# A change to a kernel

A Trainium2 kernel in raw Bass. Each change is traced through the code before it is run; then its result is given, and at the end why.

## The inputs

From the reference program:

~~~python
D_MODEL = 1024
BATCH = 1
SEQ = 512
DEPTH = 1
CHUNK = 64
N_MEM = 256
EPS = 1e-6
NEG_INF = -1e30
N_NORMS = 6
BRANCH_DIM = D_MODEL // 2
N_BRANCH = 3
HEAD_DIM = 64
A_Q_HEADS = BRANCH_DIM // HEAD_DIM
A_KV_HEADS = 2
A_GROUP = A_Q_HEADS // A_KV_HEADS
A_Q_DIM = A_Q_HEADS * HEAD_DIM
A_KV_DIM = A_KV_HEADS * HEAD_DIM
WINDOW = 128
WINDOW_CHUNKS = WINDOW // CHUNK
ATT_BLOCK = 128
SGU_CHUNK = 128
SGU_GROUPS = 4
SGU_DIM = BRANCH_DIM
SGU_GROUP_DIM = SGU_DIM // SGU_GROUPS
POOL_WINDOWS = (2, 4, 8, 16)
POOL_GROUPS = 4
POOL_DIM = BRANCH_DIM
POOL_GROUP_DIM = POOL_DIM // POOL_GROUPS
IN_SIZES = (A_Q_DIM, A_KV_DIM, A_KV_DIM, SGU_DIM, SGU_DIM, POOL_DIM, N_BRANCH * D_MODEL)
IN_DIM = A_Q_DIM + 2 * A_KV_DIM + 2 * SGU_DIM + POOL_DIM + N_BRANCH * D_MODEL
MEM_HEADS = 4
MEM_HEAD_DIM = 128
MEM_DIM = MEM_HEADS * MEM_HEAD_DIM
D_FF = 4 * D_MODEL
MLA_HEADS = 8
MLA_Q_RANK = 384
MLA_KV_RANK = 256
MLA_NOPE_DIM = 64
MLA_ROPE_DIM = 32
MLA_V_DIM = 64
FOX_HEADS = 8
def setup_inputs(seed=0):
    out = dict(first_inputs(seed))
    for name, value in second_inputs(seed + 1).items():
        if name != "x":
            out[name + "_2"] = value
    return out
def setup_inputs(seed=0):
    import zlib
    import numpy as np
    out = dict(_drawn_inputs(seed))
    spreads = {}
    factors = {'attn_sinks': 8.0,
     'b_ada_2': 8.0,
     'norm1_g_2': 8.0,
     'mla_qa_g_2': 8.0,
     'mla_kva_g_2': 8.0,
     'w_uq_2': 4.902,
     'mla_q_g_2': 8.0,
     'mla_k_g_2': 8.0,
     'fox_q_g_2': 8.0,
     'fox_k_g_2': 8.0,
     'b_f_2': 4.184,
     'norm2_g_2': 8.0}
    for name, (base, spread) in spreads.items():
        noise = np.random.default_rng([zlib.crc32(name.encode()), seed]).standard_normal(out[name].shape)
        drawn = base * np.exp(spread * noise) if base else spread * noise
        out[name] = __import__('jax').numpy.asarray(drawn.astype(out[name].dtype))
    for name, factor in factors.items():
        out[name] = (out[name] * factor).astype(out[name].dtype)
    return out
~~~

## The kernel

This version passes the check below. Parts that the changes do not touch are left out, as marked.

~~~python
import math
from contextlib import ExitStack
import numpy as np
import concourse.bass as bass
from concourse import mybir
F32 = mybir.dt.float32
U32 = mybir.dt.uint32
I32 = mybir.dt.int32
ALU = mybir.AluOpType
ACT = mybir.ActivationFunctionType
AX_X = mybir.AxisListType.X
P = 128
# ... lines 13 to 21 left out
FAR = 1e30
# ... lines 23 to 121 left out
for _h in range(HALVES):
    for _name, _n in OUTS:
# ... lines 124 to 126 left out
        _at += _n if _h else _n - EARLY_OUTS.get(_name, 0)
# ... lines 128 to 130 left out
for _h in range(HALVES):
    for _name, _n in (("x0", 4), ("mem", 4), ("z1", 8), ("x1", 4), ("z2", 8), ("x2", 4), ("z3", 8), ("x3", 4), ("latent", 5), ("next", 8)):
        if _h and _name in ("x0", "mem", "next"):
# ... lines 134 to 137 left out
ADDED[0, "x0"], ADDED[0, "mem"] = 1, 2
# ... lines 139 to 143 left out
    return (2 if h == 0 else 4 * h + 4 if h < HEADS - 1 else 4 * h + 2) + t
STAGES = ("norm0", "sgu", "qkv", "band", "sp", "branch0", "branch1", "branch2", "out", "norm1", "q_mem", "mem", "o_mem",
          "norm2", "up", "down", "norm3", "cq", "lat", "fox_qk", "turn", "mla", "fturn", "fox", "o2", "h2", "pq", "end")
MAGIC = 12582912.0
TWO_PI_A = 6.28125
TWO_PI_B = 0.0019350051879882812
TWO_PI_C = 2 * math.pi - TWO_PI_A - TWO_PI_B
class Steps:
    def __init__(self, eng, own):
        self.eng, self.own, self.count = eng, own, {}
    def __call__(self, ins, sem=None):
        sem = self.own if sem is None else sem
        n = self.count.get(sem.name, 0) + 1
        self.count[sem.name] = n
        ins.then_inc(sem, 1)
        self.eng.wait_ge(sem, n)
class Pace:
    HEAD, BOTH, TAIL, BEHIND = 2.6, 3.6, 1.9, 6.0
    def __init__(self):
        self.mark, self.lin = {}, []
    def at(self, hf, stage, part=0.0):
        a = self.mark[hf, stage]
        b = self.mark[hf, STAGES[STAGES.index(stage) + 1]] if stage != "end" else a
        return a + part * (b - a)
    def dot(self, n):
        if n >= HALF_ROWS:
            return math.inf
        first = self.mark[0, "pq"] + 12.0
        return first + self.HEAD * min(n, V_LAG) + self.BOTH * max(n - V_LAG, 0)
    def batch(self, b):
        i = N_CG * b + N_CG - 1
        if i >= HALF_ROWS - V_HELD:
            return math.inf
        last = HALF_ROWS - 1 - V_LAG
        return self.dot(V_LAG + min(i, last)) + max(i - last, 0) * self.TAIL + self.BEHIND
# ... lines 179 to 187 stand in the diff
def attention_plan():
    plan = {}
    u = g = r = 0
    ro_prev = None
    for hf in range(HALVES):
        for kind, heads in (("band", 8), ("mem", 4), ("mla", 8), ("fox", 8)):
            units = []
            for tl in range(TH):
                t = TH * hf + tl
                for h in range(heads):
                    if kind == "band":
                        blocks = [tl, tl + 1] if t else [1]
                    elif kind == "mem":
                        blocks = [0, 1]
                    else:
                        blocks = list(range(t + 1))
                    units.append(dict(u=u, g=g, t=t, tl=tl, hf=hf, h=h, blocks=blocks, last=h == heads - 1))
                    u += 1
                g += 1
            n = len(units)
            ends = {}
            for i in range(n + 6):
                if 2 <= i <= n + 1:
                    units[i - 2]["r"] = r
                    r += 1
                if 3 <= i <= n + 2 and units[i - 3]["last"]:
                    ends[i + 2] = units[i - 3]
                if i in ends:
                    ends[i]["ro"], ends[i]["ro_prev"] = r, ro_prev
                    ro_prev = r
                    r += 1
            plan[hf, kind] = dict(units=units, heads=heads, dv=512 // heads, end=u, ends=ends)
    return plan
def build(nc, T, out):
    plan = attention_plan()
    pace = Pace()
    with ExitStack() as ctx:
# ... lines 225 to 320 left out
        at = [0]
        def sm(n):
            at[0] += n
            return small[:, at[0] - n:at[0]]
# ... lines 325 to 386 left out
        def _(sp):
# ... lines 388 to 398 left out
            for hf in range(HALVES):
# ... lines 400 to 402 left out
                else:
# ... lines 404 to 420 left out
                    mla = plan[1, "mla"]["units"]
                    for h in range(HEADS):
                        sp.wait_ge(S["s_ready"], mla[HEADS + h]["u"] + 1)
                        sp.dma_start(kT[0:FQK, h, 0:W], fkT_d[:, h, :]).then_inc(S["fox_back"], 16)
                    sp.wait_ge(S["av_done"], plan[1, "mla"]["end"])
                    sp.dma_start(v_mla[:, 0:TH, :], v_fox_d).then_inc(S["vfox_back"], 16)
                sp.wait_ge(S["av_done"], plan[hf, "fox"]["end"])
# ... lines 428 to 450 left out
        def _(gp):
# ... lines 452 to 476 left out
            def gather_u(n):
# ... lines 478 to 482 left out
                    gp.wait_ge(S["rows_saved"], 16)
                if n >= U_BUFS:
                    before = before_in_slot(n, U_BUFS, U_MORE, U_WIDE)
                    if before is not None:
                        gp.wait_ge(S["u_used"], before + 1)
                    else:
                        gp.wait_ge(S["lin_evacuated"], LIN[1]["end"])
                gather(u_buf, T["peer_u"], u_slot(n)[0], idx[:, t % 2, j:j + 1], u_landed)
            def gather_v(n):
                k, col = n // PAIR, n % PAIR // TOPK * TOPK + group_of(n)
                if n % PAIR == 0:
                    gp.wait_ge(S["idxT_ready"], k + 1)
                if n >= V_BUFS:
                    before = before_in_slot(n, V_BUFS, V_MORE, V_WIDE)
                    if before is not None:
                        gp.wait_ge(S["v_used"], before // N_CG + 1)
                    else:
                        gp.wait_ge(S["lin_evacuated"], LIN[1]["end"])
                gather(v_buf, T["peer_v"], v_slot(n)[0], idx_v[:, k % 4, col:col + 1], v_landed)
            for hf in range(HALVES):
                n0 = hf * HALF_ROWS
                for m in range(HALF_ROWS):
                    gather_u(n0 + m)
                    for first, lag, count in ((n0 - V_HELD, HELD_FROM, V_HELD if hf else 0), (n0, V_LAG, HALF_ROWS)):
                        i = m - lag
                        if 0 <= i < count and i % N_CG == N_CG - 1:
                            for s in range(N_CG):
                                gather_v(first + i - (N_CG - 1) + s)
                for n in range(HALF_ROWS - V_LAG, HALF_ROWS - (0 if hf else V_HELD)):
                    gather_v(n0 + n)
        @block.tensor
        def _(pe):
            chunk = [0]
            release = [0]
            lin = [0]
            clock = [0.0]
# ... lines 519 to 528 stand in the diff
            def mmw(o, lhsT, rhs, **kw):
                ins = pe.matmul(o, lhsT, rhs, **kw)
                if release[0]:
                    ins.then_inc(S["w_used"], release[0])
                    release[0] = 0
                return ins
            def take():
                c = chunk[0]
                chunk[0] += 1
                pe.wait_ge(w_landed[c % RING], 16 * (c // RING + 1))
                return ring[:, c % RING, :]
            def bank():
                n = lin[0] - 3
                if n > 0:
                    pe.wait_ge(S["lin_evacuated"], n)
                lin[0] += 1
                return psum[(lin[0] - 1) % 4]
            def results(ins, n=1):
                ins.then_inc(S["lin_ready"], n)
                pace.lin += [clock[0]] * n
            def linear_fm(src, n_chunks, kb=KB, first_wait=None):
                for c in range(n_chunks):
                    w = take()
                    for m in range(KB // kb):
                        b = bank()
                        for k in range(kb):
                            if first_wait is not None and c == 0 and m == 0:
                                first_wait(k)
                            last = mmw(b[:, 0:W], w[:, (m * kb + k) * P:(m * kb + k + 1) * P], src[:, k, :],
                                       start=k == 0, stop=k == kb - 1)
                        results(last)
                    release[0] += 1
                    tick(3.55)
            def tok_chunks(banks, src, c0, c1, n_chunks, width, kb=KB, first_wait=None):
                for c in range(c0, c1):
                    w = take()
                    for kk in range(kb // n_chunks):
                        k = c * (kb // n_chunks) + kk
                        if first_wait is not None:
# ... lines 568 to 572 left out
                    tick(3.55)
# ... lines 574 to 579 left out
            def sums_of_added(hf, name, b=None):
                b = bank() if b is None else b
# ... lines 582 to 590 left out
            def sums(nb, first=0, sq=sqT, b=None, each=1):
                b = bank() if b is None else b
                for k in range(nb):
                    if k % each == 0:
# ... lines 595 to 600 left out
            def spread(may_fill=False, r=rstd):
                norms[0] += 1
                if may_fill:
                    fill()
# ... lines 605 to 608 left out
            def norm(hf, name):
                sums_of_added(hf, name)
                spread(True)
                clock[0] += 6.0
                fill()
# ... lines 614 to 657 left out
                            last = mmw(early_bank[t][:, :], hT[:, k, t * P:(t + 1) * P], w[:, kk * 512:(kk + 1) * 512],
                                       start=k == 0, stop=k == KB - 1)
                            if k == KB - 1:
                                last.then_inc(S["early_ready"], 1)
                            if t == TH - 1 and kk == 1:
                                release[0] += 1
                            done += 1
                            yield done
            def o2_early():
                done = 0
                pe.wait_ge(S["early_evacuated"], FOX_K_EARLY + TH)
                for half, tiles in ((0, range(TH)), (1, range(1))):
                    for c in range(2):
                        w = take()
                        for kk in range(2):
                            for t in tiles:
                                k = 2 * c + kk
                                mmw(o2_bank[half][t], oT[:, k, t * P:(t + 1) * P], w[:, kk * 512:(kk + 1) * 512],
                                    start=k == 0, stop=False)
                                if kk == 1 and t == tiles[-1]:
                                    release[0] += 1
                                done += 1
                                yield done
            def attend(hf, kind, each, q_of, k_of, v_of, early=None, total=0, steps=1):
                early_done = 0
                units, dv, ends = plan[hf, kind]["units"], plan[hf, kind]["dv"], plan[hf, kind]["ends"]
                n = len(units)
                pe.wait_ge(S["lin_evacuated"], lin[0])
                def turned_room(r):
                    if r >= 2:
                        pe.wait_ge(S["pt_copied"], r - 1)
                for i in range(n + 6):
                    if i < n:
                        x = units[i]
                        u = x["u"]
                        if u >= 2:
# ... lines 694 to 701 stand in the diff
                        pe.wait_ge(S["p_ready"], u + 1)
                        turned_room(x["r"])
                        for j in range(len(x["blocks"])):
                            last = pe.transpose(pt_bank[x["r"] % 2][:, j * P:(j + 1) * P], probs[:, u % 3, j * P:(j + 1) * P], ident)
                        last.then_inc(S["pt_ready"], 1)
                    if 3 <= i <= n + 2:
                        x = units[i - 3]
                        u, g = x["u"], x["g"]
                        pe.wait_ge(S["pt_copied"], x["r"] + 1)
                        if x["h"] == 0 and g >= 1:
                            pe.wait_ge(S["o_normed"], g)
                        for j, kb_ in enumerate(x["blocks"]):
                            last = mm(o_bank[:, x["h"] * dv:(x["h"] + 1) * dv], probsT[:, u % 2, j * P:(j + 1) * P],
                                      v_of(x, kb_), start=j == 0, stop=j == len(x["blocks"]) - 1)
                        last.then_inc(S["av_done"], 1)
                    if i in ends:
                        x = ends[i]
                        pe.wait_ge(S["o_normed"], x["g"] + 1)
                        turned_room(x["ro"])
                        for j in range(4):
                            last = pe.transpose(pt_bank[x["ro"] % 2][:, j * P:(j + 1) * P], o_tok[:, j * P:(j + 1) * P], ident)
# ... lines 723 to 729 stand in the diff
                if k >= 1:
                    pe.wait_ge(S["wide_ready"], PH * k)
                for h in range(PH):
                    last = mm(turn_bank[:, h * TOPK:(h + 1) * TOPK], placed_e[:, h * P:(h + 1) * P], cst[:, CST["group"]],
                              start=True, stop=True)
                last.then_inc(S["idx_turned"], 1)
            def turn_w(k):
                pe.wait_ge(S["w_ready"], k + 1)
                pe.wait_ge(S["idxT_ready"], k + 1)
                for h in range(PH):
                    last = pe.transpose(turn_bank[:, (h + 1) * P:(h + 2) * P], placed_w[:, h * P:(h + 1) * P], ident)
                last.then_inc(S["w_turned"], 1)
            def combine(b):
                for s in range(N_CG):
                    slot, fills = v_slot(N_CG * b + s)
                    pe.wait_ge(v_landed[slot], 16 * (fills + 1))
                h, i = divmod(b, PER_HEAD)
                t, q = divmod(b, CG)
                if i == 0:
                    pe.wait_ge(S["wide_ready"], h + 1)
                if q == 0 and t >= 1:
                    pe.wait_ge(S["y_freed"], t)
                for half in range(2):
                    for s in range(N_CG):
                        lo = h % PH * WIDE + i * P + s * CG
                        slot, _ = v_slot(N_CG * b + s)
                        last = mm(y_bank[half][s * CG:(s + 1) * CG, :], w_wide[:, lo:lo + CG],
                                  v_buf[slot][:, half * 512:(half + 1) * 512],
                                  start=q == 0, stop=q == CG - 1, skip_group_check=True)
                last.then_inc(S["v_used"], 1)
            def experts():
                for k in range(NT * PAIRS):
                    b = PER_PAIR * k
                    if k == 0:
                        yield pace.dot(8)
                        turn_idx(0)
                        yield pace.batch(0) - 8.0
                        turn_w(0)
                    for q in range(PER_PAIR):
                        ends_half = (k + 1) % (TH * PAIRS) == 0
                        if q == (4 if ends_half else 1) and k + 1 < NT * PAIRS:
                            yield math.inf if ends_half else pace.batch(b + q) + EARLY - 1.0
                            turn_idx(k + 1)
                        if q == PER_PAIR - 1 and k + 1 < NT * PAIRS:
                            yield pace.batch(b + q)
                            turn_w(k + 1)
                        yield pace.batch(b + q) + (FIRST if (b + q) % CG == 0 else 0.0)
                        combine(b + q)
            def dense(hf):
                def mark(stage):
                    pace.mark[hf, stage] = clock[0]
                mark("norm0")
                mark("sgu")
                if hf == 0:
# ... lines 784 to 792 left out
                    sums_of_added(0, "mem")
# ... lines 794 to 800 left out
                mark("qkv")
# ... lines 802 to 804 left out
                mark("band")
# ... lines 806 to 808 left out
                attend(hf, "band", 2.0,
# ... lines 810 to 825 left out
                tick(4.0)
# ... lines 827 to 853 left out
                mark("mem")
                if hf:
                    pe.wait_ge(S["mem_back"], 32)
                attend(hf, "mem", 2.2,
# ... lines 858 to 882 left out
                for m in range(KB):
                    b = bank()
                    for q in range(4):
# ... lines 886 to 890 left out
                        tick(3.55)
# ... lines 892 to 894 left out
                sums(KB, each=2)
                spread(True)
                clock[0] += 6.0
                fill()
# ... lines 899 to 910 left out
                def linear_latent(first, nb, width):
# ... lines 912 to 922 left out
                    tick(nb * 3.3)
# ... lines 924 to 939 left out
                def heads_fm(src, width):
# ... lines 941 to 946 left out
                    tick(6.0)
# ... lines 948 to 950 left out
                mark("mla")
                if hf:
                    pe.wait_ge(S["mla_back"], 32)
                attend(hf, "mla", 2.6,
# ... lines 955 to 963 left out
                mark("fox")
# ... lines 965 to 967 left out
                attend(hf, "fox", 2.6,
# ... lines 969 to 980 left out
                tick(3.5)
                if hf == 0:
                    for c in (2, 3):
# ... lines 984 to 993 left out
                        tick(3.55)
# ... lines 995 to 1000 left out
                for t in range(TH):
# ... lines 1002 to 1006 left out
                    tick(7.1)
# ... lines 1008 to 1011 left out
                clock[0] += 6.0
                fill()
# ... lines 1014 to 1020 left out
                tick(6.0)
# ... lines 1022 to 1024 left out
                if hf == 0:
                    experts_now[0] = Between(experts())
                pe.wait_ge(S["lin_evacuated"], LIN[hf]["pq"])
                pe.wait_ge(S["sub_in"], 16 * (hf + 1))
                def key_scores(h):
# ... lines 1030 to 1036 left out
                    tick(1.0)
# ... lines 1038 to 1048 left out
            experts_now[0].rest()
        @block.scalar
        def _(ac):
            lin = [0]
            def ready(n=1, between=True):
                lin[0] += n
                if between:
                    experts_now.until(pace.lin[lin[0] - 1])
                ac.wait_ge(S["lin_ready"], lin[0])
                return psum[(lin[0] - 1) % 4]
            def evac(dst, func=ACT.Copy, width=512, rows_=P, src=None, **kw):
                b = ready()
                s = b[0:rows_, 0:width] if src is None else src(b)
# ... lines 1062 to 1065 left out
            def squares(src_of, nb, wait=None, sq=sqT):
                for k in range(nb):
                    if wait is not None:
# ... lines 1069 to 1071 left out
            def norm_std(width, std=std, times=None):
# ... lines 1073 to 1076 left out
                if times is None:
# ... lines 1078 to 1082 left out
            def gates_early():
                for c in range(GATES_EARLY):
                    while by_step(GATES_EARLY * KB, GATES_STEPS, (yield)) < KB * (c + 1):
# ... lines 1086 to 1088 left out
            def mod_early():
                for half in range(2):
                    while by_step(MOD_MM, MOD_STEPS, (yield)) < half + 1:
# ... lines 1092 to 1094 left out
                while by_step(MOD_MM, MOD_STEPS, (yield)) < MOD_MM:
# ... lines 1096 to 1098 left out
            def fox_k_early():
                while by_step(FOX_K_MM, FOX_K_STEPS, (yield)) < FOX_K_MM:
# ... lines 1101 to 1115 left out
            def attend(hf, kind, dst, early=None):
                units, ends = plan[hf, kind]["units"], plan[hf, kind]["ends"]
                n = len(units)
                if early is not None:
                    next(early)
                for i in range(n + 6):
                    until(hf, kind, i / (n + 6))
                    if i < n:
# ... lines 1124 to 1129 left out
                        ac.activation(probs[:, u % 3, 0:nk], s_bank[u % 2][:, 0:nk], ACT.Exp,
                                      scale=neg_r[:, x["tl"]:x["tl"] + 1] if kind == "mem" else -1.0,
                                      bias=neg_m[:, pr, x["h"]:x["h"] + 1],
                                      accum_out=row_sum[:, pr, x["h"]:x["h"] + 1]).then_inc(S["p_ready"], 1)
                        if kind == "band" and x["last"]:
# ... lines 1135 to 1149 left out
                    if early is not None and i:
                        try:
                            early.send(i - 1)
                        except StopIteration:
                            early = None
                assert early is None, kind
            def gate_exp(k):
                ac.wait_ge(S["gate_arg"], k + 1)
                g = gate_w[:, k % 2, :]
                ac.activation(g, g, ACT.Exp).then_inc(S["gate_exp"], 1)
            def gelu(k):
                ac.wait_ge(S["u_used"], PAIR * (k + 1))
                ac.activation(dots[:, k % 2, :], dots[:, k % 2, :], ACT.Gelu_apprx_tanh).then_inc(S["gl_ready"], 1)
            def widen(h):
                k = h // PH
                ac.wait_ge(S["w_turned"], k + 1)
                if h == 0:
                    ac.wait_ge(S["wide_zero"], 1)
                if h >= PH:
                    ac.wait_ge(S["v_used"], PER_HEAD * (h - PH + 1))
                lo, at_ = h % PH * WIDE, (1 + h % PH) * P
                step = P + GT
                ac.activation(w_wide[:, lo:lo + PER_HEAD * step].rearrange("p (i w) -> p i w", i=PER_HEAD)[:, :, 0:P]
                              .rearrange("p i (s c) -> p i s c", s=N_CG)[:, :, :, 0:GT],
                              turn_bank[:, at_:at_ + P].rearrange("p (s i a) -> p i s a", s=N_CG, i=PER_HEAD),
                              ACT.Copy).then_inc(S["wide_ready"], 1)
            def experts():
                for k in range(NT * PAIRS):
                    b = PER_PAIR * k
                    yield pace.dot(PAIR * k + 20)
                    gate_exp(k)
                    yield pace.dot(PAIR * k + PAIR - 1) + 12.0
                    gelu(k)
                    yield pace.batch(b - 1) + 6.0 if b % (TH * CG) else pace.batch(b) - 6.0
                    widen(PH * k)
                    yield pace.batch(b) - 2.0
                    widen(PH * k + 1)
            experts_now = Between(experts())
            def until(hf, stage, part=0.0):
                if hf:
                    experts_now.until(pace.at(hf, stage, part))
            def dense(hf):
                if hf == 0:
                    ac.dma_start(xT, T["xT"][0]).then_inc(S["x_in"], 16)
                    ac.dma_start(cst[:, :], T["cst"]).then_inc(S["consts_in"], 16)
                    ac.wait_ge(S["x_in"], 16)
                    square_pairs(xT)
                    ac.wait_ge(S["ones_ready"], 2)
                    norm_std(D)
                    ac.wait_ge(S["cols_in"], 16)
                    ac.activation(silu_c, cols[:, COLS["c"]], ACT.Sigmoid).then_inc(S["sig_c"], 1)
                until(hf, "sgu")
                if hf == 0:
                    ac.wait_ge(S["mem_in"], 16)
                    square_pairs(memT)
                    ac.wait_ge(S["rstd_ready"], 1)
                for t in range(TH):
                    evac(vS[:, t, :], ACT.Gelu_apprx_tanh, **(dict(scale=rstd[:, t:t + 1]) if hf == 0 else {}))
                if hf == 0:
                    norm_std(D)
                else:
                    ac.wait_ge(S["x2_saved"], 16)
                for j in range(4):
                    evac(cT[:, j, POOL_PAD:], width=W)
                until(hf, "sgu", 0.6)
                for j in range(4):
                    evac(uT[:, j, :], ACT.Gelu_apprx_tanh, width=W)
                ac.wait_ge(S["v_sq_ready"], TH * (hf + 1))
                ac.wait_ge(S["rstd_ready"], norms[0])
                ac.activation(std, rstd, ACT.Sqrt, scale=1.0 / 512, bias=eps[:, 0:1]).then_inc(S["vstd_ready"], 1)
                for t in range(TH):
                    evac(v1[:, 1 + t, :], width=P)
                until(hf, "qkv", 0.2)
                for j in range(4):
                    b = ready()
                    ac.activation(q1T[0:64, j, :], b[0:64, 0:W], ACT.Copy, scale=-0.125)
                    ac.activation(q1T[64:128, 4 + j, :], b[64:128, 0:W], ACT.Copy, scale=-0.125).then_inc(S["lin_evacuated"], 1)
                evac(k1T[:, P:], width=W)
                until(hf, "band")
                attend(hf, "band", yaT, None if hf else gates_early())
# ... lines 1230 to 1251 left out
                def residual_pair(n, j, gain=None):
                    ac.wait_ge(S["x_ready"], KB // 2 * (3 * hf + n) + j + 1)
                    if gain is not None:
# ... lines 1255 to 1278 left out
                for j in range(4):
                    if j == FIRST_OUTS:
                        norm_std(D)
                    evac(qmT[:, j, :], width=W, scale=-1.0 / math.sqrt(128))
                attend(hf, "mem", ymT, None if hf else mod_early())
# ... lines 1284 to 1389 left out
                attend(hf, "mla", oT[:, 0:4, :], None if hf else fox_k_early())
# ... lines 1391 to 1400 left out
                attend(hf, "fox", oT[:, 4:8, :])
# ... lines 1402 to 1443 left out
            experts_now.rest()
        @block.vector
        def _(ve):
            st = Steps(ve, S["dve_own"])
            norms = [0]
            def evacuated(n):
                experts_now.until(pace.lin[n - 1])
                ve.wait_ge(S["lin_evacuated"], n)
            spreads = [0]
            def factor(sums_out, std=std, rstd=rstd, times=None):
                norms[0] += 1
                ve.wait_ge(S["lin_evacuated"], sums_out + 1)
                st(ve.reciprocal(rstd, std), None if times is not None else S["rstd_ready"])
                if times is not None:
# ... lines 1458 to 1467 left out
            def add_squares(hf, name, of):
                for k in range(KB - 1):
                    experts_now.until(pace.lin[LIN[hf][of] + k])
                    ve.wait_ge(S["sq_ready"], SQUARES[hf][name] + k + 1)
                    if k:
                        st(ve.tensor_tensor(sqT[:, 0, :], sqT[:, 0, :], sqT[:, k, :], ALU.add),
                           S["sq_added"] if k == KB - 2 else None)
            def add_pairs(hf, name):
                for j in range(KB // 2):
                    ve.wait_ge(S["sq_ready"], SQUARES[hf][name] + j + 1)
                    if j:
                        st(ve.tensor_tensor(sqT[:, 0:2, :], sqT[:, 0:2, :], sqT[:, 2 * j:2 * j + 2, :], ALU.add),
                           S["sq_added"] if j == KB // 2 - 1 else None)
            def residual(sums_out, times=None):
                spread(sums_out, times=times)
                r = rbc.unsqueeze(1).to_broadcast([P, 2, W])
                for j in range(KB // 2):
                    k2 = slice(2 * j, 2 * j + 2)
                    st(ve.tensor_tensor(zT[:, k2, :], zT[:, k2, :], r, ALU.mult))
                    st(ve.tensor_tensor(xT[:, k2, :], xT[:, k2, :], zT[:, k2, :], ALU.add), S["x_ready"])
            ada_done = [0]
            def ada_to(n):
                while ada_done[0] < n:
                    ada(ada_done[0])
                    ada_done[0] += 1
            def ada(a):
                s = a % 6
                if a == 0:
                    ve.wait_ge(S["ada_b_in"], 16)
                if s == 0:
                    st(ve.tensor_copy(c_now, silu_c[:, a // 6:a // 6 + 1]))
                ve.wait_ge(ada_landed[a % ADA_RING], 16 * (a // ADA_RING + 1))
                st(ve.scalar_tensor_tensor(mod[:, s, :], ada_ring[:, a % ADA_RING, :], c_now[:, 0:1], mod[:, s, :],
                                           ALU.mult, ALU.add), S["ada_used"])
            def attend(hf, kind, early=None):
                units, heads, ends = plan[hf, kind]["units"], plan[hf, kind]["heads"], plan[hf, kind]["ends"]
                dv = 512 // heads
# ... lines 1505 to 1511 stand in the diff
                        nk = len(x["blocks"]) * P
                        s = s_bank[u % 2]
                        ve.wait_ge(S["s_ready"], u + 1)
                        low = neg_m[:, pr, h:h + 1]
                        causal = cst[:, CST["mask_causal"]][:, SEQ - nk:]
                        if kind == "band":
                            st(ve.tensor_tensor_reduce(out=s[:, 0:nk], in0=s[:, 0:nk], in1=cst[:, CST["mask_band"]][:, 256 - nk:256],
                                                       scale=1.0, scalar=3.0e38, op0=ALU.add, op1=ALU.min, accum_out=mx[:, pr, h:h + 1]))
                            st(ve.tensor_tensor(low, mx[:, pr, h:h + 1], rows[:, ROWS["sinks"]][:, h:h + 1], ALU.min), S["neg_ready"])
                        elif kind == "mem":
                            st(ve.tensor_reduce(low, s[:, 0:nk], axis=AX_X, op=ALU.min))
                            st(ve.tensor_tensor(low, low, r_q[:, x["tl"]:x["tl"] + 1], ALU.mult), S["neg_ready"])
                        else:
                            st(ve.tensor_tensor_reduce(out=s[:, 0:nk], in0=s[:, 0:nk], in1=causal, scale=1.0, scalar=3.0e38,
                                                       op0=ALU.add, op1=ALU.min, accum_out=low), S["neg_ready"])
                        if x["last"] and kind == "band":
                            st(ve.tensor_tensor(sink_e[:, pr, :], neg_m[:, pr, :], rows[:, ROWS["sinks"]], ALU.subtract), S["sink_arg"])
                    if i in ends:
                        x = ends[i]
                        g, pr = x["g"], x["g"] % 2
                        ve.wait_ge(S["av_done"], x["u"] + 1)
                        if kind == "band":
                            ve.wait_ge(S["sink_exp"], x["t"] + 1)
                            st(ve.tensor_tensor(row_sum[:, pr, :], row_sum[:, pr, :], sink_e[:, pr, :], ALU.add))
                        st(ve.reciprocal(row_sum[:, pr, 0:heads], row_sum[:, pr, 0:heads]))
                        if x["ro_prev"] is not None:
                            ve.wait_ge(S["pt_ready"], x["ro_prev"] + 1)
                        st(ve.tensor_tensor(o_tok.rearrange("p (h d) -> p h d", h=heads),
                                            o_bank[:, :].rearrange("p (h d) -> p h d", h=heads),
                                            row_sum[:, pr, 0:heads].unsqueeze(2).to_broadcast([P, heads, dv]), ALU.mult), S["o_normed"])
                    if early is not None:
                        next(early, None)
                assert early is None or next(early, None) is None
            def top16(vals, v_out, i_out):
                st(ve.max(v_out[:, 0:8], vals))
# ... lines 1547 to 1632 left out
            def experts():
                for hf in range(HALVES):
                    n0, r0, k0 = hf * HALF_ROWS, hf * TH * HEADS, hf * TH * PAIRS
                    yield pace.dot(n0) - 12.0
                    for r in (r0, r0 + 1):
                        for _ in route(r):
                            yield pace.dot(n0)
                    gather_lists(k0)
                    routing = None
                    for n in range(n0, n0 + HALF_ROWS):
                        k, j = n // PAIR, n % PAIR
                        yield pace.dot(n)
                        dot(n)
                        if j == 4 and k > k0:
                            weigh(k - 1)
                        if j % TOPK == 6 and n // TOPK + 2 < r0 + TH * HEADS:
                            routing = route(n // TOPK + 2)
                        if j % TOPK >= 6 and routing is not None:
                            yield pace.dot(n) + 1.3
                            next(routing, None)
                        if j == 24:
                            turned_idx(k)
                        if j == PAIR - 2 and k + 1 < k0 + TH * PAIRS:
                            for _ in routing:
                                pass
                            gather_lists(k + 1)
                        if hf and n == n0 + HELD_FROM + V_HELD + 10:
                            finish(1)
                            add_back(0)
                            add_back(1)
                        if n == n0 + ROWS_PER_TILE + V_LAG + 4:
                            finish(TH * hf)
                            if hf:
                                add_back(TH)
                    yield pace.dot(n0 + HALF_ROWS - 1) + 6.0
                    weigh(k0 + TH * PAIRS - 1)
                finish(3)
# ... lines 1670 to 1678 stand in the diff
                    st(ve.memset(q1T[64:128, 0:4, :], 0.0))
                    st(ve.memset(q1T[0:64, 4:8, :], 0.0), S["q_zero"])
                if hf == 0:
                    ve.wait_ge(S["cols_in"], 16)
                    ve.wait_ge(S["x_in"], 16)
                    for k in range(KB):
                        st(ve.tensor_scalar(x0T[:, k, :], xT[:, k, :], cols[:, COLS["g0"]][:, k:k + 1], None, ALU.mult), S["x0_ready"])
                    add_pairs(0, "x0")
                    factor(lin["ss0"])
                    add_pairs(0, "mem")
                    spread_done()
                    scale_blocks(hT, xT, cols[:, COLS["g0"]], KB, S["h_ready"])
                    ve.wait_ge(S["sig_c"], 1)
                    st(ve.tensor_tensor(silu_c, silu_c, cols[:, COLS["c"]], ALU.mult), S["silu_ready"])
                    st(ve.memset(cT[:, :, 0:POOL_PAD], 0.0))
                else:
                    ve.wait_ge(S["lin_evacuated"], LIN[0]["end"])
                    ve.wait_ge(S["x2_saved"], 16)
                    st(ve.tensor_copy(cT[:, :, 0:POOL_PAD], c_prev[:, :, :]))
                    st(ve.tensor_copy(k1T[:, 0:P], k_prev[:, :]))
                    st(ve.tensor_copy(v1[:, 0, :], v_prev[:, :]), S["prev_ready"])
                if hf:
                    zero_q()
                until(hf, "sgu")
                ve.wait_ge(S["sgu_back" if hf else "sgu_in"], 48)
                st(ve.memset(w_spT[64:P, :, 0:64], 0.0), S["wsp_ready"])
                until(hf, "sgu", 0.4)
                if hf == 0:
                    spread(lin["ss_mem"])
                    scale_blocks(memT, memT, cols[:, COLS["g_mem"]], KB, S["mem_ready"])
                for t in range(TH):
                    evacuated(lin["sgu_v"] + t + 1)
                    sq = region(S0 + 2048 + 512 * t, 512)
                    st(ve.tensor_tensor(sq, vS[:, t, :], vS[:, t, :], ALU.mult))
                    st(ve.reduce_sum(rstd[:, t:t + 1], sq, axis=AX_X), S["v_sq_ready"])
                if hf == 0:
                    zero_q()
                until(hf, "sgu", 0.7)
                if hf == 0:
                    evacuated(lin["pool_c"] + 4)
                    st(ve.tensor_copy(c_prev[:, :, :], cT[:, :, W:CW]))
                    ve.wait_ge(S["cnt_in"], 16)
                for g in range(4):
                    until(hf, "sgu", 0.7 + 0.07 * g)
                    evacuated(lin["pool_c"] + g + 1)
                    src = cT[:, g, :]
                    for lvl in range(g + 1):
                        dst = (pool_a, pool_b)[lvl % 2]
                        sh = 1 << lvl
                        lo = 2 * sh - 1
                        st(ve.tensor_tensor(dst[:, lo:], src[:, lo:], src[:, lo - sh:CW - sh], ALU.add))
                        src = dst
                    lo = POOL_PAD
                    if hf == 0:
                        lo = 2 * POOL_PAD
                        st(ve.tensor_tensor(src[:, POOL_PAD:lo], src[:, POOL_PAD:lo], inv_cnt[:, g, :], ALU.mult))
                        st(ve.tensor_tensor(cT[:, g, POOL_PAD:lo], src[:, POOL_PAD:lo], cT[:, g, POOL_PAD:lo], ALU.subtract))
                    st(ve.scalar_tensor_tensor(cT[:, g, lo:], src[:, lo:], 1.0 / (2 << g), cT[:, g, lo:], ALU.mult, ALU.subtract),
                       S["pooled_ready"])
                until(hf, "qkv", 0.3)
                ve.wait_ge(S["vstd_ready"], hf + 1)
# ... lines 1740 to 1746 stand in the diff
                    st(ve.tensor_scalar(rows[:, ROWS["sinks"]], rows[:, ROWS["sinks"]], -1.0, None, ALU.mult))
                attend(hf, "band")
                if hf == 0:
                    st(ve.tensor_copy(k_prev[:, :], k1T[:, TH * P:]))
                    st(ve.tensor_copy(v_prev[:, :], v1[:, TH, :]))
                for g in range(4):
                    evacuated(lin["sp"] + g + 1)
                    sp = spT[:, g, :].rearrange("p (t i) -> p t i", t=TH)
                    st(ve.tensor_tensor(sp, sp, b_sp_row[:, g, :].unsqueeze(1).to_broadcast([P, TH, P]), ALU.add))
                    st(ve.tensor_tensor(uT[:, g, :], uT[:, g, :], spT[:, g, :], ALU.mult), S["yb_ready"])
                for n in range(3):
                    until(hf, f"branch{n}", 0.66)
                    if hf == 0:
                        ada_to(8 + 10 * (n + 1))
                    if hf == 0 and n == 0:
                        ve.wait_ge(S["gates_ready"], 1)
                    for k in range(KB):
                        until(hf, f"branch{n}", (8 + k / 2) / 12)
                        evacuated(lin[f"branch{n}"] + k + 1)
                        if n == 0:
                            st(ve.tensor_tensor(merged[:, k, :], gates[:, k, :], sqT[:, k, :], ALU.mult), S["merged_ready"])
                        else:
                            st(ve.tensor_tensor(sqT[:, k, :], gates[:, k, :], sqT[:, k, :], ALU.mult))
                            st(ve.tensor_tensor(merged[:, k, :], merged[:, k, :], sqT[:, k, :], ALU.add), S["merged_ready"])
                if hf == 0:
                    ada_to(48)
                add_squares(hf, "z1", "out")
                until(hf, "out", 0.95)
                residual(lin["ss1"])
                add_pairs(hf, "x1")
                evacuated(lin["ss2"] + 1)
                factor(lin["ss2"])
                st(ve.tensor_copy(r_q, rstd))
                st(ve.tensor_scalar(neg_r, rstd, -1.0, None, ALU.mult), S["rq_ready"])
                until(hf, "mem")
                attend(hf, "mem")
# ... lines 1783 to 1802 left out
                if hf == 0:
# ... lines 1804 to 1808 left out
                    st(ve.tensor_scalar(turns, ang, 1.0 / (2 * math.pi), MAGIC, ALU.mult, ALU.add))
                    st(ve.tensor_scalar(turns, turns, -MAGIC, None, ALU.add))
                    for part in (TWO_PI_A, TWO_PI_B, TWO_PI_C):
                        st(ve.scalar_tensor_tensor(ang, turns, -part, ang, ALU.mult, ALU.add))
                    lim = 3.1415925
                    st(ve.tensor_scalar(sin_t, ang, lim, -lim, ALU.min, ALU.max))
                    st(ve.tensor_scalar(cos_t, ang, math.pi / 2, None, ALU.add))
                    st(ve.tensor_scalar(turns, cos_t, math.pi, -2 * math.pi, ALU.is_gt, ALU.mult))
# ... lines 1817 to 1893 left out
                attend(hf, "mla", None if hf else fox_k_early())
                until(hf, "fox")
                attend(hf, "fox")
# ... lines 1897 to 1920 left out
                if hf == 0:
# ... lines 1922 to 1924 left out
                    experts_now.until(pace.at(0, "end"))
            for hf in range(HALVES):
                dense(hf)
            experts_now.rest()
# ... lines 1929 to 1946 left out
def lay_out(i):
# ... lines 1948 to 1979 left out
    band = np.where((kc <= qc) & (kc >= qc - 2), 0.0, FAR)
    causal = np.where(np.arange(SEQ)[None] <= r + SEQ - P, 0.0, FAR)
    inv_freq = (np.float32(10000.0) ** (-np.arange(0, 32, 2, dtype=np.float32) / np.float32(32))).astype(np.float32)
    cst = np.concatenate([np.eye(P), band, causal, np.tile(inv_freq, (P, 1)),
# ... lines 1984 to 1991 left out
    return {
        "w_stream": c_(np.concatenate(parts, axis=0)), "xT": c_(np.stack([fm(x[h * W:(h + 1) * W]) for h in range(HALVES)])),
        "memT": c_(fm(g("mem")[0])), "cols": c_(cols),
# ... lines 1995 to 2002 left out
def kernel(**inputs):
# ... lines 2004 to 2007 left out
    T = {n: nc.dram_tensor("in_" + n, a.shape, mybir.dt.from_np(a.dtype), kind="ExternalInput").ap() for n, a in arrays.items()}
    out = nc.dram_tensor("out", (SEQ, D), F32, kind="ExternalOutput").ap()
# ... lines 2010 to 2012 left out
~~~

## The check

Each version is built for the chip and then run in the instruction-level simulator with its race detector on. The run must end, and the outputs must be finite and agree with the reference within bounds. A version can fail by a data race, a semaphore race, a deadlock, NaN or inf, wrong values, a read of memory that it has not written, or a refusal by the build. The simulator fills memory that was never written with NaN and refuses most reads of bytes that still belong to an earlier tile.

## Change 1, to the kernel above

~~~diff
--- before.py
+++ after.py
@@ -179,9 +179,10 @@
 class Between:
     def __init__(self, work):
         self.work, self.next = work, next(work)
-    def until(self, now):
-        while self.next is not None and self.next <= now:
+    def until(self, now, most=math.inf):
+        while self.next is not None and self.next <= now and most > 0:
             self.next = next(self.work, None)
+            most -= 1
     def rest(self):
         while self.next is not None:
             self.next = next(self.work, None)
@@ -519,10 +520,11 @@
             experts_now = [None]
             mm = pe.matmul
             EARLY, LATE, FIRST = 4.0, 5.0, 4.0
-            def tick(us):
+            LATE_ATTENDING = 12.0
+            def tick(us, late=LATE):
                 clock[0] += us
                 if experts_now[0] is not None:
-                    experts_now[0].until(clock[0] - LATE)
+                    experts_now[0].until(clock[0] - late)
             def fill():
                 if experts_now[0] is not None:
                     experts_now[0].until(clock[0] + EARLY)
@@ -694,8 +696,8 @@
                             pe.wait_ge(S["p_ready"], u - 1)
                         b0, nk = x["blocks"][0], len(x["blocks"]) * P
                         mm(s_bank[u % 2][:, 0:nk], q_of(x), k_of(x, b0 * P, nk), start=True, stop=True).then_inc(S["s_ready"], 1)
-                        if i == 1:
-                            fill()
+                        if i == 1 and experts_now[0] is not None:
+                            experts_now[0].until(clock[0] - 2.0)
                     if 2 <= i <= n + 1:
                         x = units[i - 2]
                         u = x["u"]
@@ -723,7 +725,7 @@
                         last.then_inc(S["pt_ready"], 1)
                     while early is not None and early_done < by_step(total, steps, i):
                         early_done = next(early)
-                    tick(each)
+                    tick(each, LATE_ATTENDING)
                 pe.wait_ge(S["pt_copied"], ends[max(ends)]["ro"] + 1)
             def turn_idx(k):
                 pe.wait_ge(S["e_ready"], k + 1)
@@ -1505,7 +1507,7 @@
                 n = len(units)
                 ends = {i - 1: x for i, x in ends.items()}
                 for i in range(n + 5):
-                    until(hf, kind, i / (n + 6))
+                    until(hf, kind, i / (n + 6), 0 if i < 2 else 1 if i < 5 else 2)
                     if i < n:
                         x = units[i]
                         u, h, pr = x["u"], x["h"], x["g"] % 2
@@ -1670,9 +1672,9 @@
                 add_back(3)
             experts_now = Between(experts())
             BEHIND = dict.fromkeys(("band", "mem", "lat", "fox_qk", "turn", "mla", "fturn", "fox"), 10.0)
-            def until(hf, stage, part=0.0):
+            def until(hf, stage, part=0.0, most=math.inf):
                 if hf:
-                    experts_now.until(pace.at(hf, stage, part) - BEHIND.get(stage, 0.0))
+                    experts_now.until(pace.at(hf, stage, part) - BEHIND.get(stage, 0.0), most)
             def dense(hf):
                 lin = LIN[hf]
                 def zero_q():
@@ -1740,7 +1742,7 @@
                 st(ve.reciprocal(rstd, std))
                 for t in range(TH):
                     st(ve.scalar_tensor_tensor(vS[:, t, :], vS[:, t, :], rstd[:, t:t + 1], g_sgu_row, ALU.mult, ALU.mult), S["vs_ready"])
-                until(hf, "qkv", 0.9)
+                until(hf, "qkv", 0.9, 1)
                 if hf == 0:
                     ada_to(8)
                     ve.wait_ge(S["rows_in"], 16)
~~~

### Trace

1. Hunks in order.
 - `Between.until` gains `most`, a cap on steps per call.
 - PE `tick` gains `late`, and `LATE_ATTENDING = 12.0` is added.
 - In PE `attend`, `fill()` at `i == 1` becomes `experts_now[0].until(clock[0] - 2.0)`.
 - The `tick(each)` in `attend` becomes `tick(each, LATE_ATTENDING)`.
 - DVE `attend` caps expert steps at 0 for i < 2, 1 for i = 2..4, then 2.
 - DVE `until` passes `most` through.
 - The DVE call at `qkv` 0.9 gets cap 1.
 No buffer, bank, shape, operand or increment is altered. Only the static place of expert instructions in the PE and DVE streams moves. Among the semaphores whose waits shift place: `w_turned`, `v_used`, `idx_turned`, `u_used`, `w_ready`.

2. `until` with `most=math.inf`: `most -= 1` stays inf, so uncapped calls behave as before. With `most = 0` the loop body never runs. Steps are deferred, never dropped: `rest()` ends each stream. Increment totals are therefore the same, and since each stream's generator keeps its own order, values such as `S["w_used"]` and `u_used` count alike.

3. Can the removed `fill()` hit `experts_now[0] is None`? In half 0 `experts_now` stays `[None]` until `pq`, and the new line tests `is not None`. Closed.

4. Memory order. Expert work and dense work could share scratch only on a schedule that the waits do not cover. `turn_bank`, `w_wide`, `v_buf` and `y_bank` are guarded by `wide_ready`, `v_used`, `v_landed` and `y_freed` in the code itself. On DVE the `st(...)` helper waits on each instruction's own semaphore. The expert generators on PE carry their own waits wherever they are placed. The buffer layout is left out, so aliasing between expert and attention scratch cannot be checked further; no printed line makes such a guard depend on placement.

5. The real question is deadlock, since each engine queue runs in order. DVE first. Does ACT wait in `gelu(k)` for `u_used` `PAIR*(k+1)` while DVE has deferred that dot behind attention work? ACT places `gelu` at `pace.dot(last) + 12.0`; DVE places the dot at +10 in `attend`.
 For `mem`, `until(hf, "mem")` is uncapped, so dots up to mem − 10 are issued. ACT at i = 1 reaches only about mem + 2.2 − 12 = mem − 9.8, and at i = 2 mem − 7.6. If ACT stalls before exp(2), PE can still run S for i = 3, and DVE passes i = 2, 3 and the expert call of i = 4: 3 steps, enough for the one dot in a 2.4 µs window (about two yields per dot). From i = 5 two steps per trip outpace 3.6 µs per dot. Closes for `mem`, and likewise for `mla` and `fox`.

6. `band` is different: the 0.9 call before it is capped at 1, and the last uncapped call is `until(hf, "qkv", 0.3)`. ACT's `until(hf, "band")` may require dots up to band − 12. With `qkv` around 20 µs, 0.3 stands near band − 14, so the unprotected window is about 2 µs, covered by the one step at 0.9 and the first at i = 2. A miss needs a pair's last dot in a very narrow interval. Thin, but probably closed.

7. DVE `weigh(k-1)` waits on ACT's gelu. DVE moving later only helps there. It yields `w_ready` later to PE's `turn_w`, but PE moved later too.

8. PE: `combine` later. `gather_v` waits `v_used` for the earlier occupant of its slot, and `gather_u` follows in the same Pool queue, so DVE dots depend on PE. Combine sits at `batch + 12`, i.e. dot(V_LAG + i) + 18. DVE's dependent dot is `V_BUFS` rows later, at +10. A few slots of 3.6 µs cover the 8 µs. The constants are left out, but any double-buffered group of `N_CG` would hold.

9. PE `turn_idx(k+1)` at q = 1 moves to `batch + 3 + 12`. DVE's `turned_idx` stands at j = 24 of the next pair. The distance depends on `V_LAG`, which is left out.

10. PE `turn_w` against ACT `widen`. ACT: `yield pace.batch(b - 1) + 6.0`, then `ac.wait_ge(S["w_turned"], k + 1)`. PE: at `q == PER_PAIR - 1`, `yield pace.batch(b + q)`, the same batch, then `turn_w(k + 1)`. With `LATE = 5.0` PE came 1 µs ahead of ACT; with 12 it comes 6 µs behind. Call the batch time B, measured from the stage start.
 ACT stalls before exp(i') where i'·each ≥ B + 6. PE's tick at the end of step i sees (i+1)·each. PE may still run through the end of step i'+1, because step i'+2 waits `p_ready` for u − 1 = i' + 1, which is exp(i'). So the turn is reached if (i'+2)·each ≥ B + 12.

11. Numbers. For each = 2.6, i'·each lies in [B+6, B+8.6), so (i'+2)·each lies in [B+11.2, B+13.8): most phases pass, the lowest 0.8 µs fails. For 2.2 the range is [B+10.4, B+12.6): most phases fail. For 2.0 it is [B+10, B+12): every phase fails. Thus a pair boundary falling inside `band` or `mem` of half 1 would likely stall ACT and PE in a ring.

12. Does one fall there? Boundaries recur every 32 × 3.6 ≈ 115 µs. Half 1's `band` lasts about 22 × 2.0 = 44 µs and `mem` 14 × 2.2 = 31 µs. A rough layout puts `band` about 135–180 µs after `pq`, `mem` near 365–400, `mla` and `fox` near 715–840. With `V_LAG` about 40, the ACT events come near 240, 355, 470, 585, 700 and 815: in the branches, by `q_mem`, in the feed-forward, before `mla`, and in `fox`, where 2.6 µs steps usually pass. `V_LAG` and several ticks are left out, so this is only an estimate.

13. The second `widen` at `batch(b) - 2.0` needs combine(b−1) at B + 12 while ACT comes at about B + 12.4. The two-trip slack of step 10 covers it.

14. Weighing: no data, value or build fault appears. The riskiest place is `wait_ge(S["w_turned"], k + 1)` against the delayed `turn_w`. On the estimated timing no boundary falls in `band` or `mem`, and the 2.6 µs trips of `fox` usually let PE reach `tick(each, LATE_ATTENDING)` in time. The forecast is a narrow pass, with deadlock the serious rival.

Verdict before the run: it passes the check (chance of passing: 57 in 100).

### Result

The version deadlocked.

~~~text
DeadlockException: Deadlock detected!
simulate(): machine quiescent with 19 timeline(s) still parked — deadlock:
  Core 0: ACT waits for PE, PE waits for ACT.
  Core 0: ACT is stuck at I-14149 (EventSemaphore, just before kernel.py:1174): w_turned (Sem192) is 6 and must be >= 7. PE I-10682 (Matmult, kernel.py:742) would add 1, but comes 5 instructions after I-10676, where PE is stuck; 9 more instructions would add to it.
  Core 0: PE is stuck at I-10676 (Matmult, kernel.py:716): pt_copied (Sem161) is 113 and must be >= 114. ACT I-14156 (Activation, kernel.py:1146) would add 1, but comes 5 instructions after I-14149, where ACT is stuck; 14 more instructions would add to it.
  Core 0: SP is stuck at I-792 (EventSemaphore, just before kernel.py:434): av_done (Sem162) is 99 and must be >= 112. PE I-10678 (Matmult, kernel.py:716) would add 1, but comes 2 instructions after I-10676, where PE is stuck; 12 more instructions would add to it.
  Core 0: PL is stuck at I-2708 (RegisterMove, just before kernel.py:476): v_used (Sem194) is 47 and m
~~~

## Trying a fix

Step 10 found this ring: ACT holds at `w_turned` 6 of 7, PE at `pt_copied` 113 of 114, unit 99 of `fox`. PE stops one trip sooner than step 10 allows, likely always missing `turn_w(6)` at 12.0. `LATE_ATTENDING` must stay below 6.0 plus one trip; 6.0 serves every attention.

~~~diff
--- before.py
+++ after.py
@@ -521,5 +521,5 @@
             mm = pe.matmul
             EARLY, LATE, FIRST = 4.0, 5.0, 4.0
-            LATE_ATTENDING = 12.0
+            LATE_ATTENDING = 6.0
             def tick(us, late=LATE):
                 clock[0] += us
~~~

ACT's stalled trip starts at or after B + 6, and PE's tick at the end of that same trip is one `each` later. With 6.0 subtracted it is still past B, so `turn_w` is issued before the blocked AV product, with 2.0 or more to spare. Buffers and counts stay as they were. The capped DVE steps and the left-out `V_LAG` could hide another ring, but the smaller delay also eases `v_used` and `idx_turned`. Chance of passing: 84 in 100.

The patched version passed the check.

The run confirms that PE's delay closed the ring and that 6.0 opens it; the patched version was not run on a chip. The patch cures the fault but gives up most of the added lag, leaving 1.0 µs over `LATE`. "must stay below 6.0 plus one trip" is too strong: that bound covers every phase of a pair boundary, a somewhat larger value passes in some phases, and a later ACT offset before `widen` would also serve. "2.0 or more to spare" assumes that left-out ticks do not stretch ACT's stages. It also assumes that ACT's trip i copies the turned probabilities of unit i − 2; those lines are left out, and the message shows only that the missing copy comes after ACT's stalled wait.

## Why change 1 failed

The deciding rule comes from the code: each stream waits in order for an increment further down the other, so the producer's pacing offset may exceed the consumer's by no more than what the producer can still run. Before the change `LATE = 5.0` kept the turn ahead of its reader. A chip would be harmed too (not run): the Trainium skill's page on debugging hangs lists unsatisfiable semaphore waits as a cause.

The trace in hindsight. Step 10 went wrong: "PE may still run through the end of step i'+1, because step i'+2 waits `p_ready`". It looked only at the score wait. In step i'+1 PE also issues the AV of `units[i - 3]`, which is unit i' − 2, after `pe.wait_ge(S["pt_copied"], x["r"] + 1)`. That printed wait should have stopped the count.

With one trip fewer, step 11's ranges become [B+8.6, B+11.2) for 2.6, [B+8.2, B+10.4) for 2.2 and [B+8, B+10) for 2.0. All lie below B + 12, so by this count a boundary that the `until(clock[0] - 2.0)` at `i == 1` does not reach fails in every phase, and "most phases pass" for `fox` is false. Step 12 had already put a pair boundary in `fox`; with the right count that meant deadlock. Step 14 repeats the error where it says that the 2.6 µs trips of `fox` "usually let PE reach" the tick in time.

Step 13's "two-trip slack" is wrong as well. Its conclusion survives on its own figures, since ACT at B + 12.4 comes after PE's B + 12.

To carry over. When a change delays one engine's interleaved work in hand-paced streams, compare the new offset with that of each engine that waits for it. Count how far the delayed engine can run past the stall using every wait in the loop body, not only the first.
